# A change to a kernel

A Trainium2 kernel in Tile. Each change is traced through the code before it is run; then its result is given, and at the end why.

## The inputs

From the reference program:

~~~python
D_MODEL = 1024
BATCH = 1
SEQ = 512
DEPTH = 1
HEAD_DIM = 64
MEM_LEN = 256
GRID_W = 64
NA_HEADS = D_MODEL // (2 * HEAD_DIM)
NA_WIN_ROWS = 8
NA_WIN_COLS = 16
DIL_PAIRS = ((128, 1), (512, 4), (2048, 16))
DIL_GROUPS = len(DIL_PAIRS)
DIL_HEADS_PER_GROUP = D_MODEL // (4 * HEAD_DIM)
DIL_HEADS = DIL_GROUPS * DIL_HEADS_PER_GROUP
DIL_BLOCK = 128
MEM_HEADS = 4
T5_BUCKETS = 32
T5_MAX_DIST = 1024
N_GROUPS = 4
EXPERTS_PER_GROUP = 8
N_EXPERTS = N_GROUPS * EXPERTS_PER_GROUP
TOP_K = 2
D_EXPERT = D_MODEL // 2
MOE_BLOCK = 256
EPS = 1e-6
NEG_INF = -1e30
NA_W = NA_HEADS * HEAD_DIM
DIL_W = DIL_HEADS * HEAD_DIM
DIL_OUT_W = DIL_HEADS_PER_GROUP * HEAD_DIM
MEM_W = MEM_HEADS * HEAD_DIM
IN_COLS = 3 * NA_W + 3 * DIL_W + MEM_W
MIX_W = NA_W + DIL_OUT_W + MEM_W
IN_SPLITS = (NA_W, 2 * NA_W, 3 * NA_W, 3 * NA_W + DIL_W, 3 * NA_W + 2 * DIL_W, 3 * NA_W + 3 * DIL_W)
kernel_name = 'hybrid_natten_dilated_memory_hmoe_encoder'
_drawn_inputs = setup_inputs
def setup_inputs(seed: int = 0) -> dict:
    key = jax.random.key(seed)
    ks = jax.random.split(key, 18)
    f32 = jnp.float32
    def nrm(k, shape, sc):
        return jax.random.normal(k, shape, f32) * sc
    L = DEPTH
    return {
        'x': nrm(ks[0], (BATCH, SEQ, D_MODEL), 1.0),
        'mem': nrm(ks[1], (BATCH, MEM_LEN, D_MODEL), 1.0),
        'g_mix': 1.0 + nrm(ks[2], (L, D_MODEL), 0.02),
        'w_in': nrm(ks[3], (L, D_MODEL, IN_COLS), D_MODEL ** -0.5),
        'qk_gain': 1.0 + nrm(ks[4], (L, 3, 2, HEAD_DIM), 0.02),
        'na_rpb': nrm(ks[5], (L, NA_HEADS, 2 * NA_WIN_ROWS - 1, 2 * NA_WIN_COLS - 1), 0.1),
        't5_table': nrm(ks[6], (T5_BUCKETS, DIL_HEADS), 0.1),
        'g_mem': 1.0 + nrm(ks[7], (L, D_MODEL), 0.02),
        'w_mem_kv': nrm(ks[8], (L, D_MODEL, 2 * MEM_W), D_MODEL ** -0.5),
        'w_out': nrm(ks[9], (L, MIX_W, D_MODEL), MIX_W ** -0.5),
        'g_ffn': 1.0 + nrm(ks[10], (L, D_MODEL), 0.02),
        'w_r1': nrm(ks[11], (L, D_MODEL, N_GROUPS), D_MODEL ** -0.5),
        'b_r1': nrm(ks[12], (L, N_GROUPS), 0.01),
        'w_r2': nrm(ks[13], (L, D_MODEL, N_EXPERTS), D_MODEL ** -0.5),
        'b_r2': nrm(ks[14], (L, N_EXPERTS), 0.01),
        'w1': nrm(ks[15], (L, N_EXPERTS, D_MODEL, D_EXPERT), D_MODEL ** -0.5),
        'w3': nrm(ks[16], (L, N_EXPERTS, D_MODEL, D_EXPERT), D_MODEL ** -0.5),
        'w2': nrm(ks[17], (L, N_EXPERTS, D_EXPERT, D_MODEL), D_EXPERT ** -0.5),
    }
def setup_inputs(seed=0):
    import zlib
    import numpy as np
    out = dict(_drawn_inputs(seed))
    spreads = {}
    factors = {'g_mix': 3.76,
     'qk_gain': 4.464,
     'na_rpb': 2.933,
     't5_table': 3.163,
     'g_mem': 8.0,
     'b_r1': 23.648,
     'b_r2': 31.448,
     'g_ffn': 8.0}
    for name, (base, spread) in spreads.items():
        noise = np.random.default_rng([zlib.crc32(name.encode()), seed]).standard_normal(out[name].shape)
        drawn = base * np.exp(spread * noise) if base else spread * noise
        out[name] = jnp.asarray(drawn.astype(out[name].dtype))
    for name, factor in factors.items():
        out[name] = (out[name] * factor).astype(out[name].dtype)
    return out
~~~

## The kernel

This version passes the check below. Parts that the changes do not touch are left out, as marked.

~~~python
import math
from contextlib import ExitStack
import numpy as np
import concourse.bass as bass
import concourse.tile as tile
from concourse import mybir
from concourse.act_sets import SETS
from concourse.masks import make_identity
from concourse._compat import with_exitstack
F32 = mybir.dt.float32
F32R = mybir.dt.float32r
BF16 = mybir.dt.bfloat16
I32 = mybir.dt.int32
U32 = mybir.dt.uint32
AF = mybir.ActivationFunctionType
ALU = mybir.AluOpType
AX = mybir.AxisListType
PS = bass.MemoryType.PSUM
DR = bass.MemoryType.DRAM
P = 128
S = 512
D = 1024
KT = D // P
M = 256
NE = 32
NPAIR = 16
CAP = 64
FAR = 1024
F = 512
EPS = 1e-6
NEG = -1e30
RING = "k2 b q k1 h h g g m m h h d e j k v w".split()
AGAIN = ["k0", "va"] + RING
LN_EXP = [s.name for s in SETS].index("natural_log_exp_and_others")
NA_KEYS = ((64, 248), (0, 248), (0, 248), (0, 192))
NA_COL = (0, 184, 184, 432)
QA, KA, VA, QD, KD, VD, QM = 0, 512, 1024, 1536, 2304, 3072, 3840
@with_exitstack
def tile_encoder(ctx: ExitStack, tc, x, mem, g_mix, g_mem, g_ffk, w_in, w_kv, w_out, gains,
                 na_tab, dil_tab, w_r, b_r, w1, w3, w2, out):
    nc = tc.nc
    V = nc.vector
    cst = ctx.enter_context(tc.tile_pool(name="cst", bufs=1))
    drp = ctx.enter_context(tc.tile_pool(name="drp", bufs=1, space=DR))
    gov = drp.tile([S, NE], F32, name="gov")
    xd = drp.tile([S, D], F32, name="xd")
    man = ExitStack()
    man.enter_context(tc.manual_schedule())
    def xtile(name, n=D):
        return cst.tile([P, 4, n], F32, name=name, tag="x", padded_shape=[P, 4, D])
    rk = ctx.enter_context(tc.tile_pool(name="rk", bufs=1))
    big = ctx.enter_context(tc.tile_pool(name="big", bufs=1))
    BUFS = {"q": 1, "g": 2, "h": 4, "b": 1, "m": 2, "k0": 1, "k1": 1, "k2": 1, "va": 1}
    x_sb = xtile("x_sb")
    gx = cst.tile([P, KT], F32, name="gx")
    gm = cst.tile([P, KT], F32, name="gm")
    gfk = cst.tile([P, 2, KT], F32, name="gfk")
    gn = cst.tile([P, 6], F32, name="gn")
    nc.scalar.add_instruction(mybir.InstLoadActFuncSet(
        name=nc.get_next_instruction_name(), engine=mybir.EngineType.Activation, ins=[], outs=[],
        act_func_set_id=LN_EXP))
    nc.scalar.dma_start(gx, g_mix)
    nc.scalar.dma_start(gn, gains)
    nc.scalar.dma_start(gm, g_mem)
    ident = cst.tile([P, P], F32, name="ident")
    make_identity(nc, ident)
    keep = ExitStack()
    r1 = keep.enter_context(tc.tile_pool(name="r1", bufs=1))
    def granule(kind, name, dt=F32):
        return big.tile([P, 4, 512], dt, name=name, tag=kind, bufs=BUFS[kind])
    att_stack = ExitStack()
    r3 = att_stack.enter_context(tc.tile_pool(name="r3", bufs=1, side="right"))
    for tag, n in (("kvm", 4), ("qTm", 4), ("dtmp", 2), ("vt", 2), ("vt", 2)):
        r3.tile([P, n * 256], F32, name="place", tag=tag, bufs=2 if tag == "vt" else 1)
    r2 = att_stack.enter_context(tc.tile_pool(name="r2", bufs=1, side="right"))
    wr = r2.tile([P, KT, 36], F32, name="wr")
    br = r2.tile([P, 36], F32, name="br")
    ps_stack = ExitStack()
    ps = ps_stack.enter_context(tc.tile_pool(name="ps", bufs=1, space=PS))
    def bank(tag, bufs, name):
        return ps.tile([P, 512], F32, name=name, tag=tag, bufs=bufs)
    NPT = 3
    pts, lgs = [0], set()
    def pt(name):
        pts[0] += 1
        return bank("pt", NPT, name)
    def pt_wait(n=1):
        while pts[0] > NPT - n:
            yield
            yield
    def lg_wait(*js):
        while any(j in lgs for j in js):
            yield
            yield
        lgs.update(js)
    active, soft_q, out_q = [], [], []
    urgency = {}
    def start(q):
        if q and q[0][0]():
            g = q.pop(0)[1]
            active.append(g)
            urgency[g] = 0
    def advance(g):
        try:
            u = next(g)
            urgency[g] = 5 if u is None else u
        except StopIteration:
            active.remove(g)
    def phase():
        for g in sorted(active, key=lambda g: urgency.get(g, 5)):
            advance(g)
    def join(g):
        active.append(g)
        advance(g)
    def step(products=None, before=None):
        pts[0] = 0
        lgs.clear()
        start(out_q)
        start(out_q)
        start(soft_q)
        phase()
        if products:
            products()
        phase()
        if before:
            before()
    def rstd_ops(st):
        return [
            ("V", 0.07, lambda: V.tensor_scalar(st[:, 1], st[:, 0], 1.0 / D, EPS, op0=ALU.mult, op1=ALU.add)),
            ("A", 0.1, lambda: nc.scalar.activation(st[:, 2], st[:, 1], AF.Ln)),
            ("A", 0.1, lambda: nc.scalar.activation(st[:, 2], st[:, 2], AF.Exp, scale=-0.5)),
            ("V", 0.07, lambda: V.tensor_mul(st[:, 3], st[:, 2], st[:, 2])),
            ("V", 0.07, lambda: V.tensor_mul(st[:, 3], st[:, 3], st[:, 1])),
            ("V", 0.07, lambda: V.tensor_scalar(st[:, 3], st[:, 3], -0.5, 1.5, op0=ALU.mult, op1=ALU.add)),
            ("V", 0.07, lambda: V.tensor_mul(st[:, 3], st[:, 3], st[:, 2])),
        ]
    def rstd_end(st):
        for _, _, op in rstd_ops(st):
            op()
        return st[:, 3]
    NW, NG = 7, 18
    first_w = granule("q", "wq", F32R)
    for tag in [f"mix{a}{c}" for a in range(3) for c in "hl"] + [f"w{i}" for i in range(4, 2 * NW)] + ["mix3h", "mix3l"]:
        r1.tile([P, 512], F32R, name="place", tag=tag)
    slots = [2 * NW - (8 * NG + 16) % (2 * NW)]
    def pieces(n):
        def piece():
            i = slots[0] % (2 * NW)
            slots[0] += 1
            t = first_w[:, i] if i < 4 else r1.tile([P, 512], F32R, name="wp", tag=f"w{i}")
            return t.rearrange("p (a b) -> p a b", b=n)
        return [piece(), piece()]
    def halves(src, dst, eng=None):
        nc.scalar.activation(dst[0], src, AF.Copy)
        (eng or nc.gpsimd).tensor_sub(dst[1], src, dst[0])
        return dst
    amid, rows_ready = {}, []
    class Group:
        def __init__(self, src, col, post, order="nat", steps=4, rows=None, dims=False):
            self.src, self.col, self.post, self.order, self.steps, self.dims = src, col, post, order, steps, dims
            self.left, self.rows = steps, hT if rows is None else rows
            self.hi, self.lo = [], []
        @property
        def done(self):
            return self.left == 0
        def load(self, parts=1):
            self.raw = granule("g", "wc").rearrange("p a (b c) -> p (a b) c", c=2 * P)
            src = self.src[:, self.col:self.col + 2 * P].rearrange("(k p) c -> p k c", p=P)
            for i in range(0, KT, KT // parts):
                ks = slice(i, i + KT // parts)
                nc.sync.dma_start(self.raw[:, ks], src[:, ks])
        def split(self, q, eng=None):
            s = self.raw[:, 2 * q:2 * q + 2]
            h, l = halves(s, pieces(2 * P), eng)
            for k in range(2):
                self.hi.append(h[:, k])
                self.lo.append(l[:, k])
        def tokens(self, a):
            if self.order == "rot":
                return [slice(a * P - 64, a * P + 64)] if a else [slice(0, 64), slice(S - 64, S)]
            return [slice(a * P, (a + 1) * P)]
# ... lines 182 to 203 left out
    def by_col(t):
        return t.rearrange("p (c r) -> p r c", r=8)
    def by_row(t):
        return t.rearrange("p (r c) -> p r c", r=8)
    def by_tok(t):
        return t.rearrange("p (s j) -> p s j", j=4)
    def places(dst, src, a, order, rot):
        n = a * P
        if order == "cls":
            return [(dst.rearrange("p (j s) -> p s j", j=4)[:, 32 * a:32 * a + 32], by_tok(src))]
        if order == "col":
            d, s = by_col(dst)[:, 2 * a:2 * a + 2], src.rearrange("p (r c) -> p r c", r=2)
            return [(d[:, :, 8:64], s[:, :, 0:56]), (d[:, :, 0:8], s[:, :, 56:64])] if rot else [(d, s)]
        if not rot:
            return [(dst[:, n:n + P], src)]
        if a == 3:
            return [(dst[:, n + 64:n + P], src[:, 0:64]), (dst[:, 0:64], src[:, 64:P])]
        return [(dst[:, n + 64:n + P + 64], src)]
    def qk_post(g, a, p, gi, order, rot, fac, dst):
# ... lines 223 to 225 left out
        sq = r2.tile([P, 2 * P], F32, name="sq", tag="sq", bufs=1)
        raw = r2.tile([P, 4, 64], F32, name="raw", tag="raw", bufs=4)
        w = r2.tile([P, 3, 4], F32, name="rw", tag="rw", bufs=5)
# ... lines 229 to 255 left out
    def v_post(g, a, p, fac, dst):
        yield
        yield 1
        nc.scalar.activation(dst, p[:, 0:2 * P], AF.Copy, scale=fac(a))
        g.left -= 1
    def v_edge(g, p):
        yield
        yield 1
        nc.scalar.activation(box_v["d"][0:64, 0, 0:256], p[0:64, 0:256], AF.Copy, scale=fac[0:64, 0, 0, 0:1])
        nc.scalar.activation(box_v["e"][0:64], p[0:64, 256:512].rearrange("p (h d) -> p h d", h=2), AF.Copy,
                             scale=fac[0:64, 2, 0, 0:1])
        g.left -= 1
    def v_turn(g, b, p, order, fac, dst):
        yield
        yield 0
        vt = r3.tile([P, S], F32, name="vt", tag="vt", bufs=2)
# ... lines 272 to 288 left out
    def logits(qT, kT, q0, ks):
        lg = [bank(f"lg{j}", 1, f"lg{j}") for j in range(2)]
        for k0, n, c0 in ks:
            for j in range(2):
                nc.tensor.matmul(lg[j][:, c0:c0 + n], qT[j * 64:(j + 1) * 64, q0:q0 + P],
                                 kT[j * 64:(j + 1) * 64, k0:k0 + n], start=True, stop=True)
        return lg
    def softmax(lg, bias, lo, hi, pr, st, fill=True):
# ... lines 297 to 308 left out
    def chunks(hi):
        return [(c, min(P, hi - c)) for c in range(0, hi, P)]
    def transpose_p(pr, cs):
        q = pt("pT")
        for j in range(2):
            for n, (c, w) in enumerate(cs):
                o = (j * len(cs) + n) * P
                nc.tensor.transpose(q[:w, o:o + P], pr[:, j, c:c + w], ident)
        return q
    def evict_p(q, cs):
        m = len(cs)
        sv = r2.tile([P, 4, P], F32, name="pTs", tag="pT", bufs=2)[:, 0:2 * m].rearrange("p (j c) q -> p j c q", c=m)
        qv = q[:, 0:2 * m * P].rearrange("p (j c q) -> p j c q", j=2, c=m)
        if all(w == P for c, w in cs):
            V.tensor_copy(sv, qv)
        else:
            for n, (c, w) in enumerate(cs):
                V.tensor_copy(sv[:w, :, n], qv[:w, :, n])
        return sv
    def pv(acc, sv, v, cs):
        for n, (c, w) in enumerate(cs):
            for j in range(2):
                nc.tensor.matmul(acc[j * 64:(j + 1) * 64, :], v(n, j)[:w, :], sv[:w, j, n, :],
                                 start=(n == 0), stop=(n == len(cs) - 1), skip_group_check=True)
    turn = [0]
    accs = {}
    live = [0]
    def acc_of(g):
        if g not in accs:
            accs[g] = bank("pv", 1, "acc")
        return accs[g]
    def ptile(name):
        live[0] += 1
        return r2.tile([P, 2, 256], F32, name=name, tag="pr", bufs=NPR)
    NPR = 4
    mixh, mixl, mixb = [None] * 8, [None] * 8, {}
    done_last = []
    def mix_tiles(k):
        t = granule("m", "mixm", F32R)
        for i in range(2):
            mixh[k // 2 * 2 + i], mixl[k // 2 * 2 + i] = t[:, 2 * i], t[:, 2 * i + 1]
    def mix_store(k, src, a=None):
        if k < 4:
            if a not in mixb:
                mixb[a] = [r1.tile([P, 4, P], F32R, name="mixb", tag=f"mix{a}{c}") for c in "hl"]
            h, l = [t[:, k] for t in mixb[a]]
        else:
            if mixh[k] is None:
                mix_tiles(k)
            h, l = (mixh[k], mixl[k]) if len(src.shape) == 2 else (by_col(mixh[k]), by_col(mixl[k]))
        nc.scalar.activation(h, src, AF.Copy)
        V.tensor_sub(l, src, h)
    def unit(g, place, a, qT, kT, ks, bias, lo, hi, v, vready, after, last, then=None):
# ... lines 362 to 365 left out
        st = r2.tile([P, 2, 4], F32, name="st", tag="st", bufs=6)
# ... lines 367 to 393 left out
    def dil_unit(hp, g, i, left):
        yield from lg_wait(0, 1)
        if g == 0:
# ... lines 397 to 404 left out
            else:
                if i % 2 == 0:
                    dil["p", i // 2] = r3.tile([P, 2, 2, 256], F32, name="dp0", tag=("qTm", "kvm")[i // 2])
# ... lines 408 to 410 left out
        else:
# ... lines 412 to 418 left out
            pr = r1.tile([P, 2, 2, P], F32, name="dp1", tag=f"mix{2 * hp + i // 2}{'hl'[i % 2]}")
# ... lines 420 to 430 left out
    def dil_merge(hp, box):
        stt = dil[hp, "st"]
        yield
        cl = r2.tile([P, 4, 2, 2, 2], F32, name="cl", tag="nat", bufs=2)
        nat = r2.tile([P, 4, 2, 2, 2], F32, name="nat", tag="nat", bufs=2)
# ... lines 436 to 454 left out
        w = r2.tile([P, 6, 4, 2], F32, name="mrg", tag="mrg", bufs=2)
# ... lines 456 to 469 left out
        al = r2.tile([P, 4, 4], F32, name="al", tag="al", bufs=1)
# ... lines 471 to 486 left out
        acl = r2.tile([P, 4, 2, 2], F32, name="acl", tag="acl", bufs=2)
        V.tensor_copy(acl.rearrange("p j g h -> p (j g h)"), q[:, 0:16])
        box.append((w, acl))
    def dil_pv(hp, g, i, box, turn_of, vready):
# ... lines 491 to 516 left out
            def v(c, j):
                h = h0 + j
                return box_v["e"][:, hp, j * 64:(j + 1) * 64] if i + c == 4 else box_v["d"][:, i + c, h * 64:(h + 1) * 64]
# ... lines 520 to 527 left out
        if i == 3 and g == 1:
            tmp = r3.tile([P, 512], F32, name="dtmp", tag="dtmp", bufs=1)
# ... lines 530 to 540 left out
    def qk_tile(base, key):
        kind = (base in (QA, KA), key)
        if kind not in qk_pairs:
            qk_pairs[kind] = granule(f"k{key}", "qk")
        i = 2 * (base in (KA, KD))
        return qk_pairs[kind][:, i:i + 2]
    hTg = {c: [granule("h", f"hT{c}{j}", F32R) for j in range(2)] for c in "hl"}
    hT = {c: [g[:, k, :] for g in hTg[c] for k in range(4)] for c in "hl"}
    mT2 = {c: [r1.tile([P, 2, M], F32R, name=f"mT{c}{q}", tag=f"mix{q}{c}") for q in range(4)] for c in "hl"}
    mT = {c: [mT2[c][k // 2][:, k % 2, :] for k in range(KT)] for c in "hl"}
    fac = cst.tile([P, 5, 2, 4], F32, name="fac")
    box_v = {}
    def facs(kind):
        return [lambda a, i=i: fac[:, kind, i, a:a + 1] for i in range(2)]
    def qk(base, gi, order, rot, dd, key):
        def post(g, a, p):
            if key not in dd:
                dd[key] = qk_tile(base, key)
                if base == QA:
                    na_prefetch(0)
                    na_prefetch(1)
            return qk_post(g, a, p, gi, order, rot, facs(0), dd[key])
        return Group(w_in, base + key * 256, post)
    mm = {}
    def mem_k(g, a, p):
        if "kv" not in mm:
            mm["kv"] = r3.tile([P, 2, 2, M], F32, name="kvm", tag="kvm")
        return qk_post(g, a, p, 5, "nat", False, facs(4), mm["kv"][:, 0])
    def mem_v(g, a, p):
        return v_post(g, a, p, facs(4)[0], mm["kv"][:, 1, a])
    def mem_q(g, a, p):
        if "q" not in mm:
            mm["q"] = r3.tile([P, 2, S], F32, name="qTm", tag="qTm")
        return qk_post(g, a, p, 4, "col", False, facs(0), mm["q"])
    def dil_v(w):
        def post(g, a, p):
            if "d" not in box_v:
                t = xtile("vd")
                box_v["d"], box_v["row"], box_v["e"] = t[:, :, 0:768], t[:, :, 768:768 + P], t[:, 0:2, 768 + P:D]
            if w == 0 and a == 0:
                return v_edge(g, p)
            if w:
                return v_turn(g, a, p, "cls", fac[:, 1, 0], box_v["d"][:, :, 256 * w + a * P:256 * w + (a + 1) * P])
            return v_post(g, a, p, facs(2)[0], box_v["d"][:, a, 0:256])
        return Group(w_in, VD + 256 * w, post, "nat" if w else "rot", dims=w > 0)
    def na_v(n):
        def post(g, b, p):
            if "a" not in box_v:
                box_v["a"] = granule("va", "va")
            return v_turn(g, b, p, "col", fac[:, 3, 0], box_v["a"][:, :, (2 * n + b) * P:(2 * n + b + 1) * P])
        return Group(w_in, VA + 256 * n, post, dims=True)
# ... lines 592 to 602 left out
    def room():
        return live[0] < NPR
# ... lines 605 to 607 left out
    def dil_logits(hp, g):
        for i in range(4):
            soft_q.append((lambda: gk[2 * g].done and (g == 1 or hp == 0 or turn[0] > TM[1]), dil_unit(hp, g, i, left[hp])))
    def mem_unit(hp, a):
        yield from unit(TM[hp], a, a, mm["q"][:, hp], mm["kv"][:, 0, hp], [(0, M, 0)], None, 0, M,
                        lambda c, j: mm["kv"][:, 1, c, (2 * hp + j) * 64:(2 * hp + j + 1) * 64], lambda: vm.done,
                        lambda acc, place: mix_store(6 + hp, acc) if a == 3 else None, a == 3)
    for hp in range(2):
        dil[hp, "st"] = r2.tile([P, 4, 3, 2, 4], F32, name="dst", tag="dst", bufs=2)
# ... lines 617 to 630 left out
    def na_prefetch(n):
        if n < len(na_order) and n not in nab:
            hp, a = na_order[n]
            lo, hi = NA_KEYS[a]
            if not nab:
                box_v["b"] = rk.tile([P, 2, 2, 256], F32, name="nab", tag="G")
            nab[n] = box_v["b"][:, n % 2]
            nc.scalar.dma_start(nab[n][:, :, 0:hi - lo],
                                na_tab[2 * hp:2 * hp + 2, :, NA_COL[a]:NA_COL[a] + hi - lo].rearrange("h p c -> p h c"))
    def na_unit(n, hp, a):
        lo, hi = NA_KEYS[a]
        ks = [(384, 128, 0), (0, 64, 128)] if a == 3 else [(128 * a + lo, hi - lo, lo)]
        def after(acc, place):
            mix_store(hp, acc[:, place], a)
            if hp == 3:
                done_last.append(a)
        yield from unit(TA[hp], a if hp < 2 else a % 2 * 2 + hp - 2, a, qTa[hp // 2][:, hp % 2], kTa[hp // 2][:, hp % 2], ks,
                        lambda j: nab[n][:, j], lo, hi,
                        lambda c, j: box_v["a"][:, (a + c) % 4, (2 * hp + j) * 64:(2 * hp + j + 1) * 64], lambda: av[hp // 2].done,
                        after, a == 3 and hp != 2, lambda: na_prefetch(n + 2))
    for n, (hp, a) in enumerate(na_order):
        soft_q.append((lambda hp=hp: ak[hp // 2].done and room(), na_unit(n, hp, a)))
    st = r2.tile([P, 4, 4], F32, name="rst", tag="rst", bufs=2)
    def rows_turn(a):
        q = [bank(f"lg{j}", 1, "rT") if a % 2 else pt("rT") for j in range(2)]
        for k in range(KT):
            nc.tensor.transpose(q[k // 4][:, k % 4 * P:(k % 4 + 1) * P], x_sb[:, a, k * P:(k + 1) * P], ident)
        return q
    def rows_split(a, q, *others):
        others = list(others) + [lambda: None] * 4
        ts = []
        for j in range(2):
            t = r2.tile([P, 2, 256], F32, name="rt", tag="pr", bufs=NPR).rearrange("p a (b c) -> p (a b) c", c=P)
# ... lines 664 to 673 left out
    def rows_squares(a):
        junk = r2.tile([P, D], BF16, name="junk", tag="pT", bufs=2)
        if a >= 2:
            V.tensor_tensor_reduce(junk, x_sb[:, a], x_sb[:, a], 1.0, 0.0, ALU.mult, ALU.add, st[:, 0, a:a + 1])
        else:
            nc.scalar.activation(junk, x_sb[:, a], AF.Square, accum_out=st[:, 0, a:a + 1])
    rdr = drp.tile([S], F32, name="rdr")
    def fac_now():
        V.tensor_copy(fac[:, 0, 0], rstd_end(st))
        factor(0)
        rows_ready.append(True)
# ... lines 685 to 708 left out
    def factor(n):
        V.scalar_tensor_tensor(fac[:, n, 1], fac[:, n, 0], 1.0 / 64, fac[:, n, 0], op0=ALU.mult, op1=ALU.mult)
    mem_sb = granule("m", "mem_sb")
    ms = [[mem_sb[:, 2 * a + f] for f in range(2)] for a in range(2)]
    def mem_rows():
# ... lines 714 to 717 left out
        sm = r2.tile([P, 4, 4], F32, name="rst", tag="rst", bufs=2)
        for a in range(2):
            for f in range(2):
                junk = r2.tile([P, 512], BF16, name="junk", tag="pT", bufs=2)
# ... lines 722 to 738 left out
                V.scalar_tensor_tensor(fac[:, 4, 1, 0:2], fac[:, 4, 0, 0:2], 1.0 / 64, fac[:, 4, 0, 0:2], op0=ALU.mult, op1=ALU.mult)
    def consts_late():
        yield
        nc.scalar.dma_start(wr, w_r.rearrange("(k p) c -> p k c", p=P))
        nc.scalar.dma_start(br, bass.AP(tensor=b_r.tensor, offset=b_r.offset, ap=[[0, P], [1, 36]]))
        nc.scalar.dma_start(gfk, g_ffk)
        yield
        yield
        yield
        yield
        V.tensor_tensor(wr, wr, gfk[:, 1].unsqueeze(2).to_broadcast([P, KT, 36]), op=ALU.mult)
    def load_x(*rows, n=1):
        for a in rows:
            for c in range(0, D, D // n):
                nc.sync.dma_start(x_sb[:, a, c:c + D // n], x[a * P:(a + 1) * P, c:c + D // n])
    q = pt("warm")
    for k in range(14):
        nc.tensor.transpose(q[:, k % 4 * P:(k % 4 + 1) * P], ident, ident)
    load_x(0, n=2)
    groups[0].load(4)
    load_x(1, 2, 3)
    groups[1].load()
    for a in range(2):
        for f in range(2):
            nc.sync.dma_start(ms[a][f], mem[a * P:(a + 1) * P, f * 512:(f + 1) * 512])
    for h in range(4):
        nc.sync.dma_start(dt[:, h], dil_tab[h])
    q = rows_turn(0)
    groups[0].split(0)
    def split_rest():
        groups[0].split(2, V)
        groups[0].split(3)
    rows_split(0, q, lambda: groups[0].split(1), *([lambda: None] * 2), split_rest)
    def rows_next():
        rows_split(1, rows_turn(1))
        for g in range(3):
            V.tensor_scalar_mul(gn[:, 2 * g:2 * g + 1], gn[:, 2 * g:2 * g + 1], 0.125)
    for a in range(2):
        rows_squares(a)
    amid[0, 2] = rows_next
    active += [rows_late(), mem_rows()]
    wo_raw, wo_parts, wo_big = {}, {}, {}
    def load_wo(n, hk):
        t = granule("g", "wo")
        nc.sync.dma_start(t, w_out[hk * 512:(hk + 1) * 512, n * 512:(n + 1) * 512].rearrange("(k p) c -> p k c", p=P))
        wo_raw[n, hk] = t
    turns = [(pr, w) for pr in range(NPAIR) for w in range(3)]
    turns[-4], turns[-3] = turns[-3], turns[-4]
    order = [(pr, w, q, h) for pr, w in turns for q in range(2) for h in range(2)]
    order[2:6] = order[4:6] + order[2:4]
    wt, rings, loaded = {}, {}, [0]
    def rows_of(t):
        return t.rearrange("p (a b) c -> p a (b c)", b=2)
    def w2_rows(e):
        return w2[e].rearrange("(p k) c -> p k c", k=4)
    def load_w(count=1):
        for _ in range(count):
            n = loaded[0]
            if n >= len(order):
                return
            loaded[0] += 1
            pr, w, q, h = order[n]
            e = pr + 16 * h
            kind = RING[n] if n < len(RING) else AGAIN[(n - len(RING)) % len(AGAIN)]
            if kind in BUFS:
                t = granule(kind, f"w{w}_{e}_{q}")
            else:
                t = rings[kind].tile([P, 4, 512], F32, name=f"w{w}_{e}_{q}", tag="ring" + kind, bufs=RING.count(kind))
            wt[pr, w, q, h] = t
            if w == 1 and pr == NPAIR - 1 and q == 1:
                for k in (0, 2) if h else ():
                    for i in range(2):
                        nc.sync.dma_start(wt[pr, w, q, i][:, k:k + 2], w3[pr + 16 * i].rearrange("(p k) c -> p k c", k=KT)[:, 4 + k:6 + k, :])
            elif w < 2:
                nc.sync.dma_start(t, (w1, w3)[w][e].rearrange("(p k) c -> p k c", k=KT)[:, 4 * q:4 * q + 4, :])
            elif pr < NPAIR - 1:
                nc.sync.dma_start(rows_of(t), w2_rows(e)[:, 2 * q:2 * q + 2, :])
            elif n < len(order) - 2:
                nc.sync.dma_start(t, w2_rows(e)[:, :, q * 512:(q + 1) * 512])
            elif n == len(order) - 1:
                for f, c in ((slice(0, 4), 0), (slice(0, 2), 256), (slice(2, 4), 256)):
                    for i in range(2):
                        nc.sync.dma_start(wt[pr, w, q, i][:, f, c:c + 256], w2_rows(pr + 16 * i)[:, f, 512 + c:512 + c + 256])
    def wo_split(n, k):
        if n == 0:
            dst = [t[:, 0] for t in pieces(512)]
        else:
            t = wo_big[k // 2]
            dst = t[:, k % 2, :], t[:, 2 + k % 2, :]
        wo_parts[n, k] = halves(wo_raw[n, k // 4][:, k % 4, :], dst)
    loads = [g.load for g in groups[2:]] + [lambda n=n, hk=hk: load_wo(n, hk) for n, hk in ((0, 1), (1, 1), (0, 0))]
    loads.pop(0)()
    for n, g in enumerate(groups):
        for a in range(g.steps):
            def products():
                post = g.products(a)
                if post:
                    active.append(post)
            def before():
                qs = range(a * 4 // g.steps, (a + 1) * 4 // g.steps)
                if n == 0:
                    qs = ((), (0,), (1, 2), (3,))[a]
                for q in qs:
                    if g is groups[-1]:
                        wo_split(0, 4 + q)
                    else:
                        groups[n + 1].split(q)
                if a == g.steps - 1:
                    loads.pop(0)()
                if n == 5 and a == 0:
                    active.append(consts_late())
            step(products, before)
    for k in (2, 3, 0, 1):
        wo_big[k] = granule("h", "wob", F32R)
    def x_rows(dram, a, n=D):
        return bass.AP(tensor=dram.tensor, offset=dram.offset + 16 * a * D, ap=[[D, 16], [64 * D, 8], [1, n]])
    def until(ready):
        n = 0
        while not ready():
            step()
            n += 1
            assert n < 100
    until(lambda: turn[0] > T0[1])
    x1 = xtile("x1")
    for a in range(4):
        nc.scalar.dma_start(x1[:, a], x_rows(x, a))
    def small(name, shape, dt=F32):
        return rk.tile(shape, dt, name=name)
# ... lines 867 to 874 left out
    lg = r2.tile([P, 4, 36], F32, name="lgt")
    O = small("O", [P, 2, 4, NE], BF16)
# ... lines 877 to 882 left out
    at = small("at", [P, 4])
# ... lines 884 to 893 left out
    def G_tile():
        return rk.tile([P, 4, P], F32, name="G", tag="G", padded_shape=[P, 8, P])
    xr, xr2, Gs, first_x = [], [], [], []
    class Task:
        def __init__(self, eng, dur, fn, deps):
            self.block = block[0]
            self.eng, self.dur, self.fn, self.deps, self.users = eng, dur, fn, [d for d in deps if d], []
            for d in self.deps:
                d.users.append(self)
            self.start, self.way = None, None
    tasks, block = [], [0]
    def task(eng, dur, fn, *deps):
        tasks.append(Task(eng, dur, fn, deps))
        return tasks[-1]
    def run_tasks():
        LAT = {"P": 0.15, "V": 0.13, "A": 0.2, "G": 0.15}
        def way(t):
            if t.way is None:
                t.way = t.dur + max([way(u) + (LAT[t.eng] if u.eng == t.eng != "P" else 0.2 if u.eng != t.eng else 0) for u in t.users], default=0)
            return t.way
# ... lines 914 to 932 left out
    NF = 3
    FIRST, LISTED = wop_order[:NF], wop_order[NF:]
    LEAD = 1.0
    def route():
        x_done, sq_done, lgt_done, free_lg, tb_done, pt_free, rl_done, mb_done, wop_prev, f_done = {}, {}, {}, {}, {}, [], {}, {}, [], {}
        parts, last_p, x_got = {}, [], {}
        def add_x(a, n, p):
            sl = x1[:, a, n * 512:(n + 1) * 512]
            V.tensor_add(sl, sl, p)
        def square(a, n):
            junk = r3.tile([P, 512], BF16, name="junk", tag="dtmp", bufs=1)
            nc.scalar.activation(junk, x1[:, a, n * 512:(n + 1) * 512], AF.Square, accum_out=sqs[:, a, n:n + 1])
        def rows(a):
            st = {}
            def turn_x(n):
                st["q", n] = bank("pt", NPT, "tTp")
                for k in range(4):
                    c = n * 512 + k * P
                    nc.tensor.transpose(st["q", n][:, k * P:(k + 1) * P], x1[:, a, c:c + P], ident)
            def copy(n):
                if "tT" not in st:
                    st["tT"] = r3.tile([P, 2, 512], F32, name="tT", tag=("qTm", "kvm")[a % 2])
                nc.scalar.activation(st["tT"][:, n], st["q", n], AF.Copy)
            def logits_x(n):
                if n == 1:
                    st["l"] = bank(f"lg{a % 2}", 1, "rl")
                for k in range(4):
                    nc.tensor.matmul(st["l"][:, 0:36], st["tT"][:, n, k * P:(k + 1) * P], wr[:, 4 * n + k, :],
                                     start=(n == 1 and k == 0), stop=(n == 0 and k == 3))
            rl = None
            for n in (1, 0):
                t = task("P", 0.46, lambda n=n: turn_x(n), x_done.get((a, n)), *pt_free[-NPT:][:1] if len(pt_free) >= NPT else ())
                c = task("A", 0.57, lambda n=n: copy(n), t, rl_done.get(a - 2))
                pt_free.append(c)
# ... lines 967 to 975 left out
            def full():
                if a % 2 == 0:
                    xr2.append(granule(("k0", "va")[a // 2], "xr"))
                xr.append(xr2[a // 2][:, 2 * (a % 2):2 * (a % 2) + 2].rearrange("p a b -> p (a b)"))
                nc.scalar.activation(xr[a], x1[:, a], AF.Copy, scale=r)
            def store():
                nc.scalar.dma_start(xd[a * P:(a + 1) * P], xr[a])
# ... lines 983 to 985 left out
        def choose(a, lgt):
            st, used = {}, [0]
            def temp(*shape):
                n = used[0]
                used[0] += math.prod(shape)
                s = slice(n, used[0])
                return lambda: st["scr"][:, s].rearrange("p (k e) -> p k e", k=shape[0]) if len(shape) == 2 else st["scr"][:, s]
            d4, bias, ge, mm, d, fm, ps_, ix = temp(4), temp(4), temp(4), temp(16), temp(NE), temp(NE), temp(2), temp(2)
            C, Cg, best, where = temp(2, 16), temp(2, 16), temp(8), temp(8)
            G4, FL, o, g = lg[:, a, 0:4], lg[:, a, 4:36], O[:, :, a], gt[:, :, a]
            def m(i):
                return mm()[:, i:i + 1]
            def v(dur, fn, *deps):
                return task("V", dur, fn, *deps)
            def first():
                st["scr"] = r2.tile([P, 4, 64], F32, name="scr", tag="raw", bufs=4).rearrange("p h d -> p (h d)")
                V.tensor_reduce(m(0), G4, axis=AX.X, op=ALU.max)
# ... lines 1003 to 1012 left out
            def rank_mm():
                st["q"] = bank(f"lg{a % 2}", 1, "rk")[:, 0:NE]
                nc.tensor.matmul(st["q"], ones, half, start=True, stop=False)
                for b in range(a):
                    nc.tensor.matmul(st["q"], ones, mb[:, b], start=False, stop=False)
                for k in range(2):
                    nc.tensor.matmul(st["q"], upper, o[:, k], start=False, stop=(k == 1))
# ... lines 1020 to 1023 left out
            def slots():
                if not Gs:
                    Gs.append(G_tile())
                V.tensor_scalar(Gs[0][:, a], places_, at[:, a:a + 1], None, op0=ALU.is_equal)
# ... lines 1028 to 1036 left out
            def e(dur, fn, *deps):
                return task(eng, dur * slow, fn, *deps)
            c_ = e(0.1, lambda: E.tensor_add(C(), o[:, :, 0:16], o[:, :, 16:32]), o0, o1)
            def v0():
                t = (r3, r2)[a // 2].tile([P, S], F32R, name="val", tag=("vt", "pT")[a // 2], bufs=2)
                st["A"], st["v"] = t[:, 0:256].rearrange("p (k s) -> p k s", k=2), t[:, 256:352].rearrange("p (k v e) -> p k v e", k=2, v=3)
                E.tensor_scalar(st["v"][:, :, 0], C(), pos1[:, a:a + 1], None, op0=ALU.mult)
# ... lines 1044 to 1051 left out
            A_ = [e(0.24, lambda k=k: E.tensor_scalar(st["A"][:, k], places_, ps_()[:, k:k + 1], None, op0=ALU.is_equal), t[k], v_) for k in range(2)]
            def first_gather():
                if a == 0:
                    first_x.append(bank("pj", 2, "xq"))
                for k in range(4):
                    nc.tensor.matmul(first_x[0][:, k * P:(k + 1) * P], xr[a][:, k::KT], Gs[0][:, a],
                                     start=(a == 0 and k == 0), stop=(a == 3), skip_group_check=True)
            x_got[a] = task("P", 0.9, first_gather, G_last[-1], f_done[a], x_got.get(a - 1), last_p[0], x_done[LISTED[-2]])
            def table():
                if a == 0:
                    tb[0] = bank("pv", 1, "tb")
                for k in range(2):
                    nc.tensor.matmul(tb[0][:, 0:48], st["A"][:, k], st["v"][:, k].rearrange("p v e -> p (v e)"),
                                     start=(a == 0 and k == 0), stop=(a == 3 and k == 1))
            tb_done[a] = task("P", 0.1, table, A_[1], A_[0], v2, tb_done.get(a - 1))
        for a, n in LISTED:
            block[0] = a
            def mm(a=a, n=n):
                wo_products(a, n, (0, 1, 2, 3))
                parts[a, n] = pos[n]
            p = task("P", 2.75, mm, *wop_prev[-2:-1], *last_p)
            last_p[:] = [p]
            x_done[a, n] = task("V", 0.67, lambda a=a, n=n: add_x(a, n, parts[a, n]), p)
            wop_prev.append(x_done[a, n])
            sq_done[a, n] = task("A", 0.8, lambda a=a, n=n: square(a, n), x_done[a, n])
        G_last = []
        for a in range(4):
            block[0] = a
            rows(a)
        task("P", 3.0, lambda: None, x_got[3])
        run_tasks()
    ON_DVE = (3,)
    tab = small("tab", [P, 32])
    slot = small("slot", [P, 4, 16])
    gate = small("gate", [P, 16])
    tb = [None]
    def wo_post(a, n, p, last):
        yield 6
        sl = x1[:, a, n * 512:(n + 1) * 512]
        V.tensor_add(sl, sl, p)
        if last:
            junk = r3.tile([P, 512], BF16, name="junk", tag="dtmp", bufs=1)
            nc.scalar.activation(junk, sl, AF.Square, accum_out=sqs[:, a, n:n + 1])
    pos = {}
    def wo_products(a, n, ks):
        p = pos[n] = bank("pj", 2, "wop")
        for k in ks:
            h, l = wo_parts[n, k]
            mh, ml = [t[:, k] for t in mixb[a]] if k < 4 else (mixh[k][:, a * P:(a + 1) * P], mixl[k][:, a * P:(a + 1) * P])
            nc.tensor.matmul(p, mh, h, start=(k == ks[0]), stop=False)
            nc.tensor.matmul(p, mh, l, start=False, stop=False)
            nc.tensor.matmul(p, ml, h, start=False, stop=(k == ks[-1]))
    def ready(ks):
        return lambda: all(mixh[k] for k in ks)
    for n in range(2):
        for a in range(4):
            def products():
                wo_products(a, n, (4, 5, 6, 7))
                join(wo_post(a, n, pos[n], False))
            def before():
                for w, k in (((1, 4 + a),), ((0, a), (1, a)))[n]:
                    wo_split(w, k)
                if a == 3 and n == 0:
                    load_wo(1, 0)
                if a == 2 and n == 1:
                    load_w(4)
                if a == 3 and n == 1:
                    load_w(4)
            until(ready((4, 5, 6, 7)))
            step(products, before)
    for a, n in FIRST:
        def products():
            wo_products(a, n, (0, 1, 2, 3))
            join(wo_post(a, n, pos[n], True))
        until(lambda: a in done_last)
        step(products)
    until(lambda: not active)
    assert not soft_q and not out_q
    route()
    load_w(2)
    keep.close()
    moe = ExitStack()
    ring_ = moe.enter_context(tc.tile_pool(name="ringd", bufs=1, reuse_waits="tile"))
    for kind in "dejk":
        rings[kind] = ring_
        ring_.tile([P, 4, 512], F32, name="place", tag="ring" + kind)
    load_w(4)
    att_stack.close()
    wk_ = moe.enter_context(tc.tile_pool(name="wk", bufs=1, side="right", reuse_waits="tile"))
    rings["v"] = rings["w"] = wk_
    for tag, n, bufs in (("rows", 4, 2), ("xT", 2, 4), ("u", 2, 1), ("uT", 2, 1), ("ringw", 8, 1), ("ringv", 8, 1)):
        for _ in range(bufs):
            wk_.tile([P, n * 256], F32, name="place", tag=tag, bufs=bufs)
    def scale_x(q, half):
        xT = wk_.tile([P, 4, P], F32, name="xT", tag="xT", bufs=4)
        V.tensor_tensor(xT, q, gfk[:, 0, 4 * half:4 * half + 4].unsqueeze(2).to_broadcast([P, 4, P]), op=ALU.mult)
        return xT
    xT = [scale_x(first_x[0].rearrange("p (k s) -> p k s", k=4), 0)]
    none = small("none", [P, 16])
    V.tensor_scalar(none, tb[0][:, 0:16], 0.0, 4096.0, op0=ALU.is_equal, op1=ALU.mult)
    V.scalar_tensor_tensor(none, tb[0][:, 0:16], -1.0, none, op0=ALU.add, op1=ALU.add)
    where_ = small("where", [P, 16], U32)
    V.tensor_copy(where_, none)
    rows_in = [wk_.tile([P, D], F32, name="rows", tag="rows", bufs=2) for _ in range(2)]
    for t in rows_in:
        nc.gpsimd.memset(t, 0.0)
    def rows_load(pr):
        if pr < NPAIR:
            nc.gpsimd.indirect_dma_start(out=rows_in[pr % 2], out_offset=None, in_=xd,
                                         in_offset=bass.IndirectOffsetOnAxis(ap=where_[:, pr:pr + 1], axis=0),
                                         bounds_check=S - 1, oob_is_err=False)
    for pr in (1, 2):
        rows_load(pr)
    for a in range(4):
        V.tensor_scalar(slot[:, a], tb[0][:, 0:16], float(a * P), None, op0=ALU.subtract)
    V.tensor_copy(tab, tb[0][:, 16:48])
    V.tensor_add(gate, tab[:, 0:16], tab[:, 16:32])
    ps_stack.close()
    ps2 = moe.enter_context(tc.tile_pool(name="ps2", bufs=1, space=PS, reuse_waits="tile"))
    def trp(name):
        return ps2.tile([P, 4, P], F32, name=name, tag="ct", bufs=5)
    def one_hot(pr):
        ot = wk_.tile([P, 4, P], F32R, name="ot", tag="ot", bufs=2)
        V.tensor_tensor(ot, iota.unsqueeze(1).to_broadcast([P, 4, P]), slot[:, :, pr:pr + 1].to_broadcast([P, 4, P]), op=ALU.is_equal)
        return ot
    def gather_first():
        q = trp("xTp")
        for k in range(4, KT):
            for a in range(4):
                nc.tensor.matmul(q[:, k - 4], xr[a][:, k::KT], Gs[0][:, a], start=(k == 4 and a == 0), stop=(a == 3), skip_group_check=True)
        return scale_x(q, 1)
    def turn_rows(pr):
        nxt = []
        for half in range(2):
            q = trp("xTp")
            for k in range(4):
                nc.tensor.transpose(q[:, k], rows_in[pr % 2][:, 4 * half + k::KT], ident)
            nxt.append(scale_x(q, half))
        rows_load(pr + 2)
        return nxt
    def up_tile(w):
        return ps2.tile([P, F], F32, name=f"h{w}", tag="hy", bufs=3)
    def up_half(pr, w, q, p):
        for k in range(4 * q, 4 * q + 4):
            for h in range(2):
                nc.tensor.matmul(p[h * 64:(h + 1) * 64, :], xT[k // 4][:, k % 4, h * 64:(h + 1) * 64], wt[pr, w, q, h][:, k % 4, :],
                                 start=(k == 0), stop=(k == KT - 1), skip_group_check=True)
            if k % 4 == 3:
                load_w(2)
    def up(pr, w):
        p = up_tile(w)
        for q in range(2):
            up_half(pr, w, q, p)
        return p
    def combine(pr, c0, n, ot, yh, yl):
        def chunks():
            for a in range(4):
                c = ps2.tile([P, 512], F32, name="c", tag="ct", bufs=5)
                nc.tensor.matmul(c, ot[:, a], yh, start=True, stop=False)
                nc.tensor.matmul(c, ot[:, a], yl, start=False, stop=True)
                sl = x1[:, a, c0:c0 + n]
                V.tensor_add(sl, sl, c)
        return chunks
    ovi = small("ovi", [1, 1], I32)
    ovp = small("ovp", [P, 1])
    def leftover():
        wkb = wk_.tile([P, 2, 4, NE], F32, name="wkb", tag="uT", bufs=1, padded_shape=[P, 4, 4, NE])
        for h in range(2):
            V.tensor_scalar(rank[:, :, 16 * h:16 * h + 16], rank[:, :, 16 * h:16 * h + 16], float(CAP + h * FAR), None, op0=ALU.is_gt)
        V.tensor_mul(wkb, O, rank.unsqueeze(1).to_broadcast([P, 2, 4, NE]))
        V.tensor_mul(wkb, wkb, gt.unsqueeze(3).to_broadcast([P, 2, 4, NE]))
        V.tensor_mul(rank, rank, mb)
        V.tensor_add(wkb[:, 0], wkb[:, 0], wkb[:, 1])
        nc.scalar.dma_start(gov.rearrange("(a p) e -> p a e", p=P), wkb[:, 0])
        V.tensor_reduce(ovp, rank.rearrange("p a e -> p (a e)"), axis=AX.X, op=ALU.add)
    def count():
        q = ps2.tile([P, 512], F32, name="ovq", tag="ct", bufs=5)
        nc.tensor.matmul(q[0:1, 0:1], ovp, onef, start=True, stop=True)
        V.tensor_copy(ovi, q[0:1, 0:1])
    load_w(2)
    between = []
    p_first = []
    def gate_half(pr):
# ... lines 1235 to 1243 left out
        u = wk_.tile([P, F], F32, name="u", tag="u", bufs=1)
        nc.scalar.activation(u, p1, AF.Silu)
        return u
    def hidden(pr, u):
# ... lines 1248 to 1259 left out
        uT = wk_.tile([P, 4, P], F32, name="uT", tag="uT", bufs=1)
# ... lines 1261 to 1264 left out
    def expert_out(pr, uT):
        ot = one_hot(pr)
        ys = [ps2.tile([P, 512], F32, name="y", tag="hy", bufs=3) for _ in range(2)]
        for q in range(2):
            for n, y in enumerate(ys):
# ... lines 1270 to 1274 left out
                if q:
                    yh, yl = [wk_.tile([P, 512], F32R, name="y" + c, tag="y" + c, bufs=2) for c in "hl"]
                    nc.scalar.activation(yh, y, AF.Copy, scale=gate[:, pr:pr + 1])
                    V.scalar_tensor_tensor(yl, y, gate[:, pr:pr + 1], yh, op0=ALU.mult, op1=ALU.subtract)
                    between.append(combine(pr, n * 512, 512, ot, yh, yl))
            load_w(2)
    def last_out(pr, uT):
        ot = one_hot(pr)
        yt, y2 = {}, {}
        def products(c0, n, fs):
            if c0 not in yt:
                yt[c0] = ps2.tile([P, 512], F32, name="y", tag="hy", bufs=3)[:, 0:n]
            for f in fs:
                for h in range(2):
                    nc.tensor.matmul(yt[c0][h * 64:(h + 1) * 64, :], uT[:, f, h * 64:(h + 1) * 64],
                                     wt[pr, 2, c0 // 512, h][:, f, c0 % 512:c0 % 512 + n],
                                     start=(f == 0), stop=(f == 3), skip_group_check=True)
        def gated(c0, n):
            yh, yl = [wk_.tile([P, 512], F32R, name="y" + c, tag="xT" if c0 else "y" + c, bufs=4 if c0 else 2)[:, 0:n] for c in "hl"]
            nc.scalar.activation(yh, yt[c0], AF.Copy, scale=gate[:, pr:pr + 1])
            V.scalar_tensor_tensor(yl, yt[c0], gate[:, pr:pr + 1], yh, op0=ALU.mult, op1=ALU.subtract)
            y2[c0] = yh, yl
        def spread_out(c, c0, n, a):
            for k, y in enumerate(y2[c0]):
                nc.tensor.matmul(c, ot[:, a], y, start=(k == 0 and c0 != 768), stop=(k == 1), skip_group_check=True)
        def store(c, c0, a):
            sl = x1[:, a, c0:c0 + 512]
            V.tensor_add(sl, sl, c)
            (nc.sync, nc.scalar)[a % 2 if c0 else 0].dma_start(x_rows(out[:, c0:c0 + 512], a, 512), sl)
        def first(*blocks):
            for a in blocks:
                c = ps2.tile([P, 512], F32, name="c", tag="ct", bufs=5)
                spread_out(c, 0, 512, a)
                store(c, 0, a)
# ... lines 1309 to 1317 left out
        cs = [ps2.tile([P, 512], F32, name="c", tag="ct", bufs=5) for a in range(4)]
# ... lines 1319 to 1336 left out
    with tc.If(flag > 0):
        with tc.tile_pool(name="ov", bufs=1) as ov, tc.tile_pool(name="ovps", bufs=1, space=PS) as ovs:
            with tc.For_i(0, NE) as e:
                ws = []
                for w, (src, kk) in enumerate(((w1, KT), (w3, KT), (w2, 4))):
                    t = ov.tile([P, kk, KT * 512 // kk], F32, name=f"ow{w}")
# ... lines 1343 to 1345 left out
                for a in range(4):
                    gv = ov.tile([P, 1], F32, name="gv")
                    nc.sync.dma_start(gv, gov[a * P:(a + 1) * P, bass.ds(e, 1)])
                    t = ov.tile([P, D], F32, name="ovt")
                    nc.sync.dma_start(t, xd[a * P:(a + 1) * P])
                    o = ov.tile([P, D], F32, name="ovo")
                    nc.sync.dma_start(o, x_rows(out, a))
                    tT = ov.tile([P, KT, P], F32, name="ovtT")
                    for k in range(KT):
                        q = ovs.tile([P, P], F32, name="ovq1")
# ... lines 1356 to 1358 left out
                    for w in range(2):
                        p = ovs.tile([P, F], F32, name=f"ovh{w}")
# ... lines 1361 to 1363 left out
                    u = ov.tile([P, F], F32, name="ovu")
                    nc.scalar.activation(u, hp[0], AF.Silu)
                    V.tensor_mul(u, u, hp[1])
                    uT = ov.tile([P, 4, P], F32, name="ovuT")
                    for f in range(4):
                        q = ovs.tile([P, P], F32, name="ovq1")
                        nc.tensor.transpose(q, u[:, f * P:(f + 1) * P], ident)
                        V.tensor_copy(uT[:, f], q)
                    for n in range(2):
                        y = ovs.tile([P, 512], F32, name="ovy")
# ... lines 1374 to 1378 left out
def _tables(na_rpb, t5_table):
# ... lines 1380 to 1384 left out
    for a, kc0, nk in ((0, 0, 23), (1, 8, 31), (3, 40, 24)):
# ... lines 1386 to 1388 left out
        kr = np.tile(np.arange(8), nk)
# ... lines 1390 to 1393 left out
    def bucket(rel):
        n = np.abs(rel)
        nf = np.maximum(n, 1).astype(np.float32)
        large = 8 + (np.log(nf / np.float32(8)) / np.float32(math.log(128.0)) * np.float32(8)).astype(np.int32)
        return (rel > 0) * 16 + np.where(n < 8, n, np.minimum(large, 15))
# ... lines 1399 to 1421 left out
def kernel(**inputs):
# ... lines 1423 to 1428 left out
    for name, v in lay.items():
        arrays[f"in_{name}_dram"] = v
        args.append(nc.dram_tensor(f"in_{name}_dram", v.shape, mybir.dt.from_np(v.dtype), kind="ExternalInput").ap())
    args.append(nc.dram_tensor("out_0_dram", (S, D), F32, kind="ExternalOutput").ap())
# ... lines 1433 to 1437 left out
~~~

## The check

Each version is built for the chip and then run in the instruction-level simulator with its race detector on. The run must end, and the outputs must be finite and agree with the reference within bounds. A version can fail by a data race, a semaphore race, a deadlock, NaN or inf, wrong values, a read of memory that it has not written, or a refusal by the build. The simulator fills memory that was never written with NaN and refuses most reads of bytes that still belong to an earlier tile. Tile gives a tile its slot at its first write; tiles of one tag take their slots in the order in which the code first writes them, while other ready work may be reordered; a deadlock over slots is found when the kernel is built.

## Change 1, to the kernel above

~~~diff
--- before.py
+++ after.py
@@ -29,8 +29,7 @@
 F = 512
 EPS = 1e-6
 NEG = -1e30
-RING = "k2 b q k1 h h g g m m h h d e j k v w".split()
-AGAIN = ["k0", "va"] + RING
+RING = "k2 b q k1 h h g g k0 va m m h h d e j k v w".split()
 LN_EXP = [s.name for s in SETS].index("natural_log_exp_and_others")
 NA_KEYS = ((64, 248), (0, 248), (0, 248), (0, 192))
 NA_COL = (0, 184, 184, 432)
@@ -799,7 +798,7 @@
             loaded[0] += 1
             pr, w, q, h = order[n]
             e = pr + 16 * h
-            kind = RING[n] if n < len(RING) else AGAIN[(n - len(RING)) % len(AGAIN)]
+            kind = RING[n % len(RING)]
             if kind in BUFS:
                 t = granule(kind, f"w{w}_{e}_{q}")
             else:
@@ -1114,7 +1113,7 @@
                 if a == 3 and n == 0:
                     load_wo(1, 0)
                 if a == 2 and n == 1:
-                    load_w(4)
+                    load_w(5)
                 if a == 3 and n == 1:
                     load_w(4)
             until(ready((4, 5, 6, 7)))
@@ -1128,7 +1127,7 @@
     until(lambda: not active)
     assert not soft_q and not out_q
     route()
-    load_w(2)
+    load_w(4)
     keep.close()
     moe = ExitStack()
     ring_ = moe.enter_context(tc.tile_pool(name="ringd", bufs=1, reuse_waits="tile"))
~~~

### Trace

1. The diff, hunk by hunk.
 - Hunk 1: `RING` gains `k0 va` after `g g`, and `AGAIN` goes. This touches big-pool tags `k0` and `va`, one buffer each, [P, 4, 512] F32.
 - Hunk 2: the tag of load n becomes `RING[n % len(RING)]`.
 - Hunk 3: the first `load_w` in the output-projection loop (a == 2, n == 1) goes from 4 to 5 loads.
 - Hunk 4: the `load_w` after `route()` goes from 2 to 4.

2. Tag sequence by hand. The old list has 18 entries, then a period of 20 beginning `k0, va, k2, b, ...`. The new list has 20 entries: 0 k2, 1 b, 2 q, 3 k1, 4 h, 5 h, 6 g, 7 g, 8 k0, 9 va, 10 m, 11 m, 12 h, 13 h, 14 d, 15 e, 16 j, 17 k, 18 v, 19 w. Load 20 is k2 again, as it was at load 20 before. The period is therefore unchanged from there on; only loads 8 to 19 move. `RING.count(kind)` stays 1 for d, e, j, k, v, w, so ring buffer counts do not change. Modulo indexing is in range for every n.

3. Do any ring tags get used before their pool exists? Before `route()` the loads are 5 + 4 = 9, that is n = 0 to 8. After `route()`, `load_w(4)` takes 9 to 12: va, m, m, h, all in `BUFS`. After `rings[kind] = ring_`, `load_w(4)` takes 13 to 16: h, d, e, j. The `load_w(2)` ahead of the expert loop takes 17 and 18: k and v, and `rings["v"] = rings["w"] = wk_` has run by then. No KeyError arises here.

4. What does load 8 hold? `turns[0:3]` is (0,0), (0,1), (0,2), four entries each, and the swap `order[2:6]` stays below 6. So n = 8 is (pr 0, w 2, q 0, h 0): the first quarter of expert 0's w2. Its branch is `pr < NPAIR - 1`, so the write is `nc.sync.dma_start(rows_of(t), w2_rows(e)[:, 0:2, :])` into a `k0` granule. Its reader is the w2 product of `expert_out(0, uT)` (those lines are partly left out). `uT` comes from `hidden` and `gate_half`, which need the up products, which read `xT`.

5. Who held `k0` before load 8? `qk_tile(base, 0)` with kind `k0`, `qk_pairs`, read by NA units of hp 0 and 1. The DMA on sync must wait for those readers; none of them needs a w2 quarter, so that wait alone can end. The exact NA order is left out, and the verdict does not need it.

6. Who takes `k0` after load 8? Inside `route()`, `full()` runs `xr2.append(granule(("k0", "va")[a // 2], "xr"))` and `nc.scalar.activation(xr[a], x1[:, a], AF.Copy, scale=r)`. For a = 0 this is tag `k0`, with `BUFS["k0"]` = 1. In the old code the first `k0` weight was load 18, traced after `route()`, so the `xr` granule came ahead of it. Now the w2 tile is first written at the a == 3, n == 1 step, ahead of `route()`, and `xr` is the next tile of that tag.

7. Can the `xr` tile obtain the only slot? It needs the release of the w2 tile, which depends on all that tile's accessors, including the `expert_out(0)` matmuls. Those need `xT`, whose first half is `scale_x(first_x[0]...)`. `first_x[0]` is written by `first_gather`, with `xr[a][:, k::KT]` as operand. The chain is: `xr` write, gather, `xT`, up products, `uT`, w2 product, release of `k0`, `xr` write. That is a closed cycle through true data dependencies and the wait for the one `k0` slot; tiles of one tag take their slots in code order, so no reordering opens it.

8. Could a second buffer or another tag loosen it? `granule` passes `bufs=BUFS[kind]`, which is 1, and `full()` names the tags itself. Nothing in the diff alters either. That `full` runs is shown by `first_gather` reading `xr[0]`.

9. The remaining place, load 9 on `va`: it comes after `route()`, hence after the a = 2, 3 `xr` granule in `va`. Its DMA waits for `gather_first` and the `store` reads, none of which need load 9. By itself it is an ordinary reuse. The asymmetry is one load: 5 + 4 crosses into index 8 where 4 + 4 would stop at 7.

10. Weighing: semaphores and shapes are untouched in form, and no unordered access appears, because the slot wait itself orders the two `k0` tiles. That wait can never be met. The forecast is a deadlock over the `k0` slot, most likely reported by the build.

Verdict before the run: it deadlocks (chance of passing: 3 in 100).

### Result

The version deadlocked.

~~~text
DeadlockException: Deadlock detected!
Tile xr_4623 (needed by I-4624, InstActivation from kernel.py::979) is waiting for a slot of tag 'k0' of pool 'big' (bufs=1); all of that tag's slots are held by w2_0_0_4485.
If the tiles on a line above must be live at the same time, raise bufs= for their tag or give some of them another tag.
  line 1432, in kernel: with _tile.TileContext(nc) as tc:
~~~

## Trying a fix

Steps 6 and 7: xr_4623 is the first activation of `full()`, and w2_0_0_4485 is load 8, holding the single `k0` buffer. The repair must trace load 8 after `route()`; `load_w(5)` set this off, and `load_w(4)` stops at index 7.

~~~diff
--- before.py
+++ after.py
@@ -1114,5 +1114,5 @@
                     load_wo(1, 0)
                 if a == 2 and n == 1:
-                    load_w(5)
+                    load_w(4)
                 if a == 3 and n == 1:
                     load_w(4)
~~~

Loads 0 to 7 precede `route()`, so both `xr` granules come first. Loads 8 to 11 then take k0, va, m and m; 12 to 17 take h, h, d, e, j and k, after the ring pool exists. Eighteen loads run ahead in 20 slots, so reuse follows reading. The risk is that `k0` and `va` are requested before `gather_first` is traced; it needs none of those loads, and pair 0's up products use only loads 0 to 7. Chance of passing: 87 in 100.

The patched version passed the check.

The build and run pass; the patched version was not run on a chip. The patch cures the fault for the check and gives up one early load: 18 loads, not 19, precede the expert loop, against 16 before the change. "xr_4623 is the first activation of `full()`" is wrong: it is the tile that I-4624, an activation, needs. "must trace load 8 after `route()`" is too strong, since another tag for load 8 would also break the cycle.

## Why change 1 failed

The rule that decides the case is the stated one: tiles of one tag are first written in the order in which the code writes them. A tile's slot is released only after all its accessors, so the earlier of two tiles with one buffer must not have a reader that depends on the later.

Before the change, the first weight with tag `k0` was load 18, traced after `route()`. By then `full()` had written its granules.

On a chip. The build stops while the instructions are being ordered, so no program exists and nothing reaches a chip.

The trace in hindsight. The forecast was right. Steps 4, 6 and 7 decided it, and the message confirms both tiles, the tag and bufs=1. Step 2 is false where it calls the period unchanged from load 20: its length stays 20, but load 28 took `m` before and takes `k0` now, so loads 28 to 39 and the same places of every later round move too. Steps 4 and 5 say quarter, but `w2_rows(e)[:, 0:2, :]` takes two of four rows per partition, which is half of expert 0's w2. Neither slip bears on the forecast. The w2 product in `expert_out`, and most of the code of `hidden` and `gate_half`, are left out, so that part of the cycle rested on names and on `last_out`'s printed form. Step 5 left the NA order open; the message names only the w2 tile as holder. Step 9's `va` reuse is borne out by the patched version, which still loads n = 9 after `route()`.

To carry over. When a prefetch count or tag order changes, list which load index each call reaches. Check that no load is first written ahead of another tile of its tag that must wait for the load's slot and on which any reader of the load depends; with one buffer, every later tile of the tag must wait for it.
